# A change to a kernel

A Trainium2 kernel in Tile. Each change is traced through the code before it is run; then its result is given, and at the end why.

## The inputs

From the reference program:

~~~python
D_MODEL = 1024
BATCH = 1
SEQ = 2048
DEPTH = 1
PLE_DIM = 256
RWKV_HEAD_DIM = 64
RWKV_WIDTH = D_MODEL // 2
RWKV_HEADS = RWKV_WIDTH // RWKV_HEAD_DIM
DECAY_LORA = 64
AAA_LORA = 64
GATE_LORA = 128
POOL_WINDOWS = (2, 4, 8, 16)
POOL_GROUPS = len(POOL_WINDOWS)
POOL_WIDTH = D_MODEL // 2
POOL_GROUP_DIM = POOL_WIDTH // POOL_GROUPS
N_BRANCHES = 2
D_FF = 4 * D_MODEL
RMS_EPS = 1e-6
GN_EPS = 64e-5
L2_EPS = 1e-12
RWKV_COLS = 3 * RWKV_WIDTH + DECAY_LORA + AAA_LORA + GATE_LORA
GATE_COLS = N_BRANCHES * D_MODEL
D_IN = RWKV_COLS + POOL_WIDTH + GATE_COLS
kernel_name = "hybrid_rwkv7_multipool_gated"
_first_inputs = setup_inputs
~~~

The reference program's inputs, by name, type and shape:

~~~text
x: float32 [1, 2048, 1024]
p: float32 [1, 1, 2048, 256]
g_mix: float32 [1, 1024]
w_in: float32 [1, 1024, 4352]
mu_shift: float32 [1, 1792]
w0: float32 [1, 512]
w_decay_up: float32 [1, 64, 512]
a0: float32 [1, 512]
w_aaa_up: float32 [1, 64, 512]
w_gate_up: float32 [1, 128, 512]
k_k: float32 [1, 512]
k_a: float32 [1, 512]
r_k: float32 [1, 8, 64]
ln_x_w: float32 [1, 512]
ln_x_b: float32 [1, 512]
pool_w: float32 [1, 4, 128, 128]
pool_scale: float32 [1, 512]
b_gates: float32 [1, 2048]
w_out_a: float32 [1, 512, 1024]
w_out_b: float32 [1, 512, 1024]
w_o: float32 [1, 1024, 1024]
g_mlp: float32 [1, 1024]
w_ff1: float32 [1, 1024, 4096]
w_ff2: float32 [1, 4096, 1024]
g_ple: float32 [1, 1024]
w_ple_gate: float32 [1, 1024, 1024]
w_ple_proj: float32 [1, 256, 1024]
g_final: float32 [1024]
~~~

## The kernel

This version passes the check below.

~~~python
import math
from contextlib import ExitStack
import numpy as np
import concourse.bass as bass
import concourse.tile as tile
from concourse import mybir
from concourse._compat import with_exitstack
F32 = mybir.dt.float32
FR = mybir.dt.float32r
BF16 = mybir.dt.bfloat16
I32 = mybir.dt.int32
AF = mybir.ActivationFunctionType
ALU = mybir.AluOpType
AX = mybir.AxisListType
P = 128
T = 2048
D = 1024
DFF = 4096
RW = 512
NPAIR = 4
L = 64
NP = 2
NG = NPAIR // NP
UT = 128
NC = UT // L
PC = NP * NC
SUB = 32
NSPLIT = P // (2 * 2 * PC)
MCOL = SUB // NSPLIT
TB = 512
NB = T // TB
WINS = (2, 4, 8, 16)
C0 = math.exp(-0.5)
MAGIC = 1597463007.0
TC_KW = dict(schedule_with_timeline_sim=True)
C_ID, C_BO = 0, 128
C_MN, C_MS, C_MI = 256, 320, 384
C_PS, C_IS = 448, 512
C_HS = 576
C_SM = 578
C_X0 = C_SM + NP * UT
C_CNT = C_X0 + MCOL * SUB
C_TOT = C_CNT + 64
def shape_constants():
    c = np.zeros((P, C_TOT), np.float32)
    i = np.arange(P)
    c[:, C_ID:C_ID + P] = np.eye(P)
    s = (i % L)[:, None]
    t = np.arange(L)[None, :]
    c[:, C_MN:C_MN + L] = -1.0 * (s < t)
    c[:, C_MS:C_MS + L] = s < t
    c[:, C_MI:C_MI + L] = s <= t
    c[:, C_IS:C_IS + L] = s == t
    c[:, C_PS:C_PS + L] = (s == t) - 1.0 / L
    c[:, C_BO:C_BO + P] = (i[:, None] // L) == (i[None, :] // L)
    c[:, C_HS] = i < L
    c[:, C_HS + 1] = i >= L
    c[:, C_SM:C_SM + NP * UT] = (np.arange(NP * UT) % L != 0)[None, :]
    for q in range(P):
        for m in range(MCOL):
            c[q, C_X0 + m * SUB + (q % NSPLIT) * MCOL + m] = -1.0
    for g, w in enumerate(WINS):
        cnt = np.minimum(np.arange(16) + 1, w).astype(np.float32)
        c[:, C_CNT + g * 16:C_CNT + (g + 1) * 16] = (np.float32(w) / cnt)[None, :]
    return c
class VecPack:
    def __init__(self):
        self.rows = 0
        self.at = {}
    def add(self, name, n):
        self.at[name] = self.rows
        self.rows += n
@with_exitstack
def hybrid_kernel(ctx, tc, consts, x, p, g_mix, w_in, mu_shift, w0, w_decay_up, a0, w_aaa_up,
                  w_gate_up, k_k, k_a, r_k, ln_x_w, ln_x_b, pool_w, pool_scale, b_gates,
                  w_out_a, w_out_b, w_o, g_mlp, w_ff1, w_ff2, g_ple, w_ple_gate, w_ple_proj,
                  g_final, out, stop=None, dbg=None):
    nc = tc.nc
    PE, ACT, DVE, POOL, SP = nc.tensor, nc.scalar, nc.vector, nc.gpsimd, nc.sync
    xv = x[0]
    pv = p[0, 0]
    outv = out[0]
    dram = ctx.enter_context(tc.tile_pool(name="dram", bufs=1, space=bass.MemoryType.DRAM))
    zD = dram.tile([P, 14, T], F32, name="zD")
    thD = dram.tile([P, 8, T], F32, name="thD")
    mbD = dram.tile([P, 8, T], F32, name="mbD")
    yaD = dram.tile([P, NPAIR, T], F32, name="yaD")
    x1D = dram.tile([T, D], F32, name="x1D")
    const = ctx.enter_context(tc.tile_pool(name="const", bufs=1))
    psum = ctx.enter_context(tc.tile_pool(name="psum", bufs=1, space=bass.MemoryType.PSUM))
    def dps():
        return psum.tile([P, 512], F32, name="d", tag="d", bufs=4)
    ident = const.tile([P, P], F32, name="ident")
    SP.dma_start(out=ident, in_=consts[:, C_ID:C_ID + P])
    clock = [0.0]
    def mm(out_, lhsT, rhs, start, stop, **kw):
        n = 1
        for d in rhs.shape[1:]:
            n *= d
        clock[0] += max(0.107, n * (4 if rhs.dtype == F32 else 1) / 2370.0)
        PE.matmul(out_, lhsT, rhs, start=start, stop=stop, **kw)
    def tr(out_, in_, idn):
        clock[0] += 0.109
        PE.transpose(out_, in_, idn)
    def bcast_row(pool, vec, name, **kw):
        t = pool.tile([P, D], F32, name=name, **kw)
        SP.dma_start(out=t, in_=vec.unsqueeze(0).broadcast_to([P, D]))
        return t
    def rsqrt(pool, src, n, tag, iters=3):
        y = pool.tile([P, n], F32, name=f"rs_y{tag}", bufs=2)
        h = pool.tile([P, n], F32, name=f"rs_h{tag}", bufs=2)
        q = pool.tile([P, n], F32, name=f"rs_q{tag}", bufs=2)
        DVE.tensor_scalar(y.bitcast(I32), src.bitcast(I32), 1, None, op0=ALU.logical_shift_right)
        DVE.tensor_scalar(y.bitcast(I32), y.bitcast(I32), -1.0, MAGIC, op0=ALU.mult, op1=ALU.add)
        DVE.tensor_scalar(h, src, -0.5, None, op0=ALU.mult)
        for _ in range(iters):
            DVE.tensor_tensor(q, y, y, ALU.mult)
            DVE.tensor_tensor(q, q, h, ALU.mult)
            DVE.scalar_tensor_tensor(y, q, 1.5, y, op0=ALU.add, op1=ALU.mult)
        return y
    def norm_tile(pool, xt, gbc, xn, tag):
        junk = pool.tile([P, D], BF16, name="junk", bufs=1)
        ss = pool.tile([P, 1], F32, name="nss", bufs=2)
        ACT.activation(out=junk, in_=xt, func=AF.Square, accum_out=ss)
        ms = pool.tile([P, 1], F32, name="nms", bufs=2)
        DVE.tensor_scalar(ms, ss, 1.0 / D, 1e-6, op0=ALU.mult, op1=ALU.add)
        r = rsqrt(pool, ms, 1, "n")
        DVE.scalar_tensor_tensor(xn, xt, r[:, 0:1], gbc, op0=ALU.mult, op1=ALU.mult)
    def transpose_split(xn, hT, col):
        for half in range(2):
            pt = dps()
            for k in range(4):
                kk = half * 4 + k
                tr(pt[:, k * P:(k + 1) * P], xn[:, kk * P:(kk + 1) * P], ident)
            pv3 = pt.rearrange("p (k t) -> p k t", t=P)
            hi = hT[:, 0, half * 4:half * 4 + 4, col:col + P]
            ACT.copy(out=hi, in_=pv3)
            DVE.tensor_tensor(hT[:, 1, half * 4:half * 4 + 4, col:col + P], pv3, hi.bitcast(F32), ALU.subtract)
    def mm3(ps, st, mv, first, last):
        mm(ps, st[0], mv[0], first, False)
        mm(ps, st[0], mv[1], False, False)
        mm(ps, st[1], mv[0], False, last)
    with ExitStack() as c1:
        const = c1.enter_context(tc.tile_pool(name="const1", bufs=1))
        cst = const.tile([P, C_TOT], F32, name="cst")
        SP.dma_start(out=cst, in_=consts)
        bones = cst[:, C_BO:C_BO + P]
        hsel = cst[:, C_HS:C_HS + 2]
        smask = cst[:, C_SM:C_SM + NP * UT]
        x0t = cst[:, C_X0:C_X0 + MCOL * SUB]
        istk = cst[:, C_IS:C_IS + L]
        pstk = cst[:, C_PS:C_PS + L]
        mneg, mstr, minc = (cst[:, o:o + L] for o in (C_MN, C_MS, C_MI))
        fg = c1.enter_context(tc.tile_pool(name="fg", bufs=1))
        rw = c1.enter_context(tc.tile_pool(name="rw", bufs=1))
        vp = VecPack()
        vecs = [("mu", mu_shift, 14), ("w0", w0, 4), ("a0", a0, 4), ("kk", k_k, 4), ("ka", k_a, 4),
                ("rk", r_k.rearrange("a h n -> a (h n)"), 4), ("lnw", ln_x_w, 4), ("lnb", ln_x_b, 4),
                ("ps", pool_scale, 4), ("bg", b_gates, 16)]
        for nm, ap, n in vecs:
            vp.add(nm, n)
        NV = vp.rows
        vrow = fg.tile([NV, P], F32, name="vrow", tag="t2k", bufs=5)
        for nm, ap, n in vecs:
            o = vp.at[nm]
            SP.dma_start(out=vrow[o:o + n, :], in_=ap[0].rearrange("(c p) -> c p", p=P))
        vps = dps()
        PE.transpose(vps[:, 0:NV], vrow, ident[0:NV, 0:NV])
        vec = const.tile([P, NV + 28], F32, name="vec")
        ACT.copy(out=vec[:, 0:NV], in_=vps[:, 0:NV])
        def col(nm, j=0, n=1):
            o = vp.at[nm] + j
            return vec[:, o:o + n]
        DVE.tensor_scalar(vec[:, NV:NV + 4], col("w0", 0, 4), 0.5, None, op0=ALU.mult)
        DVE.tensor_scalar(vec[:, NV + 4:NV + 8], col("a0", 0, 4), 0.5, None, op0=ALU.mult)
        DVE.tensor_scalar(vec[:, NV + 8:NV + 12], col("ka", 0, 4), -1.0, 1.0, op0=ALU.mult, op1=ALU.add)
        DVE.tensor_scalar(vec[:, NV + 12:NV + 28], col("bg", 0, 16), 0.5, None, op0=ALU.mult)
        w0h = vec[:, NV:NV + 4]
        a0h = vec[:, NV + 4:NV + 8]
        ka1 = vec[:, NV + 8:NV + 12]
        bgh = vec[:, NV + 12:NV + 28]
        wda = const.tile([P, RW], F32, name="wda")
        SP.dma_start(out=wda[0:64, :], in_=w_decay_up[0])
        SP.dma_start(out=wda[64:128, :], in_=w_aaa_up[0])
        wgu = const.tile([P, RW], F32, name="wgu")
        SP.dma_start(out=wgu, in_=w_gate_up[0])
        plw = const.tile([P, 4, P], F32, name="plw")
        SP.dma_start(out=plw, in_=pool_w[0].rearrange("g i o -> i g o"))
        rkbd = const.tile([P, NPAIR, P], F32, name="rkbd")
        for j in range(NPAIR):
            DVE.tensor_scalar(rkbd[:, j, :], bones, col("rk", j), None, op0=ALU.mult)
        gbc = bcast_row(const, g_mix[0], "gmix")
        carry = const.tile([P, 4, 15], F32, name="carry")
        POOL.memset(carry, 0.0)
        def static(shape, name, n, zero=True):
            r = []
            for i in range(n):
                t = rw.tile(shape, F32, name=f"{name}{i}")
                if zero:
                    POOL.memset(t, 0.0)
                r.append(t)
            return r
        lw_s = static([P, P], "lw", 1)
        la_s = static([P, P], "la", 1)
        bd = {}
        for nm, n in (("bdb", 1), ("bdk", 1), ("bdv", 1), ("al", 2), ("rho", 2), ("Bt", 2), ("Ct", 2), ("Dt", 2),
                      ("aof", 2), ("xd", 2), ("ybd", 1)):
            bd[nm] = static([P, PC, P], nm, n)
        e_s = static([P, PC, L + 1], "E", 1, zero=False)
        for t in e_s:
            POOL.memset(t[:, :, 0:1], 1.0)
        state = {}
        for g in range(NG):
            s = rw.tile([P, NP, L], F32, name="S", tag=f"S{g}", bufs=2)
            POOL.memset(s, 0.0)
            state[g] = s
        def wtile(src, k, n):
            raw = fg.tile([P, 1024], F32, name="wr", tag="wr", bufs=2)
            rv = raw[:, 0:k * n].rearrange("p (k n) -> p k n", n=n)
            SP.dma_start(out=rv, in_=src)
            wf = fg.tile([P, 2, 1024], FR, name="wf", tag="wf", bufs=3)
            hi = wf[:, 0, 0:k * n]
            ACT.copy(out=hi, in_=raw[:, 0:k * n])
            DVE.tensor_tensor(wf[:, 1, 0:k * n], raw[:, 0:k * n], hi.bitcast(F32), ALU.subtract)
            return wf.rearrange("p s (k n) -> p s k n", n=n)
        def t2k(shape=(P, 512), name="t2k"):
            return fg.tile(list(shape), F32, name=name, tag="t2k", bufs=5)
        winv = w_in[0].rearrange("(k p) c -> p k c", p=P)
        zorder = []
        for g in range(NG):
            for base in (0, 512, 1024):
                for j in range(NP):
                    zorder.append(base // P + g * NP + j)
        zorder += [12, 13]
        mug = const.tile([P, NG, 3 * NP + 2], F32, name="mug")
        for g in range(NG):
            for i in range(3):
                DVE.tensor_copy(mug[:, g, i * NP:(i + 1) * NP], col("mu", zorder[g * 3 * NP + i * NP], NP))
            DVE.tensor_copy(mug[:, g, 3 * NP:], col("mu", 12, 2))
        z_done = [False] * NB
        r_left = [TB // UT * NG] * NB
        def stage_A(b):
            t0 = b * TB
            hT = fg.tile([P, 2, 8, TB], FR, name="hT", tag="big", bufs=1)
            for j in range(4):
                xt = fg.tile([P, D], F32, name="xt", tag="xt", bufs=2)
                SP.dma_start(out=xt, in_=xv[t0 + j * P:t0 + (j + 1) * P, :])
                norm_tile(fg, xt, gbc, xt, "m")
                transpose_split(xt, hT, j * P)
                yield
            def proj(ps, c0):
                wf = wtile(winv[:, :, c0:c0 + P], 8, P)
                for k in range(8):
                    mm3(ps, (wf[:, 0, k, :], wf[:, 1, k, :]), (hT[:, 0, k, :], hT[:, 1, k, :]), k == 0, k == 7)
                    yield
            for zi, m in sorted(enumerate(zorder), key=lambda e: (-1 if e[0] >= 12 else e[0])):
                ps = dps()
                yield from proj(ps, m * P)
                ze = t2k()
                ACT.copy(out=ze, in_=ps)
                SP.dma_start(out=zD[:, zi, t0:t0 + TB], in_=ze)
            z_done[b] = True
            mx = fg.tile([P, 2, 4, TB], FR, name="mx", tag="yx", bufs=1)
            def pool_tail(g, pd):
                ps2 = dps()
                mm(ps2, plw[:, g, :], pd, True, True)
                ACT.activation(out=mx[:, 0, g, :], in_=ps2, func=AF.Copy, scale=col("ps", g))
                DVE.scalar_tensor_tensor(mx[:, 1, g, :], ps2, col("ps", g), mx[:, 0, g, :].bitcast(F32),
                                         op0=ALU.mult, op1=ALU.subtract)
            pend = None
            for g, w in enumerate(WINS):
                ps = dps()
                yield from proj(ps, 1792 + g * P)
                W = 15 + TB
                zp = fg.tile([P, W], F32, name="zp", tag="pl", bufs=3)
                POOL.tensor_copy(zp[:, 0:15], carry[:, g, :])
                ACT.copy(out=zp[:, 15:W], in_=ps)
                POOL.tensor_copy(carry[:, g, :], zp[:, TB:W])
                cur, lo, sh = zp, 0, 1
                while sh < w:
                    lo += sh
                    nx = fg.tile([P, W], F32, name="zs", tag="pl", bufs=3)
                    POOL.tensor_tensor(nx[:, lo:W], cur[:, lo:W], cur[:, lo - sh:W - sh], ALU.add)
                    cur, sh = nx, sh * 2
                if b == 0:
                    POOL.tensor_tensor(cur[:, 15:31], cur[:, 15:31], cst[:, C_CNT + g * 16:C_CNT + (g + 1) * 16],
                                       ALU.mult)
                pd = t2k()
                DVE.scalar_tensor_tensor(pd, cur[:, 15:W], 1.0 / w, zp[:, 15:W], op0=ALU.mult, op1=ALU.subtract)
                if pend is not None:
                    pool_tail(*pend)
                    yield
                pend = (g, pd)
            wbv = w_out_b[0].rearrange("(k p) c -> p k c", p=P)
            wob = None
            for m in range(8):
                ps = dps()
                yield from proj(ps, 2304 + m * P)
                th = t2k()
                ACT.activation(out=th, in_=ps, func=AF.Tanh, bias=bgh[:, m:m + 1], scale=0.5)
                SP.dma_start(out=thD[:, m, t0:t0 + TB], in_=th)
                if m == 0:
                    pool_tail(*pend)
                    yield
                ps = dps()
                yield from proj(ps, 3328 + m * P)
                th = t2k()
                ACT.activation(out=th, in_=ps, func=AF.Tanh, bias=bgh[:, 8 + m:9 + m], scale=0.5)
                if m % 2 == 0:
                    wob = wtile(wbv[:, :, m * P:(m + 2) * P], 4, 2 * P)
                ps = dps()
                sl = slice((m % 2) * P, (m % 2 + 1) * P)
                for k in range(4):
                    mm3(ps, (wob[:, 0, k, sl], wob[:, 1, k, sl]), (mx[:, 0, k, :], mx[:, 1, k, :]), k == 0, k == 3)
                    yield
                mb = t2k()
                DVE.scalar_tensor_tensor(mb, th, 1.0, ps, op0=ALU.add, op1=ALU.mult)
                SP.dma_start(out=mbD[:, m, t0:t0 + TB], in_=mb)
        def stage_B(b):
            yield lambda: r_left[b] == 0
            t0 = b * TB
            ya = fg.tile([P, 2, 4, TB], FR, name="ya", tag="yx", bufs=1)
            for k in range(4):
                yt = t2k()
                SP.dma_start(out=yt, in_=yaD[:, k, t0:t0 + TB])
                ACT.copy(out=ya[:, 0, k, :], in_=yt)
                DVE.tensor_tensor(ya[:, 1, k, :], yt, ya[:, 0, k, :].bitcast(F32), ALU.subtract)
            mg = fg.tile([P, 2, 8, TB], FR, name="mg", tag="big", bufs=1)
            wav = w_out_a[0].rearrange("(k p) c -> p k c", p=P)
            woa = None
            for m in range(8):
                if m % 2 == 0:
                    woa = wtile(wav[:, :, m * P:(m + 2) * P], 4, 2 * P)
                ps = dps()
                sl = slice((m % 2) * P, (m % 2 + 1) * P)
                for k in range(4):
                    mm3(ps, (woa[:, 0, k, sl], woa[:, 1, k, sl]), (ya[:, 0, k, :], ya[:, 1, k, :]), k == 0, k == 3)
                    yield
                th = t2k()
                SP.dma_start(out=th, in_=thD[:, m, t0:t0 + TB])
                mb = t2k()
                SP.dma_start(out=mb, in_=mbD[:, m, t0:t0 + TB])
                DVE.scalar_tensor_tensor(th, th, 1.0, ps, op0=ALU.add, op1=ALU.mult)
                POOL.tensor_tensor(th, th, mb, ALU.add)
                ACT.activation(out=mg[:, 0, m, :], in_=th, func=AF.Copy, scale=0.5)
                DVE.scalar_tensor_tensor(mg[:, 1, m, :], th, 0.5, mg[:, 0, m, :].bitcast(F32),
                                         op0=ALU.mult, op1=ALU.subtract)
            wov = w_o[0].rearrange("(k p) c -> p k c", p=P)
            for n in range(2):
                pss = [dps() for _ in range(4)]
                for kq in range(4):
                    wf = wtile(wov[:, 2 * kq:2 * kq + 2, n * 512:(n + 1) * 512], 2, 512)
                    for kk in range(2):
                        k = 2 * kq + kk
                        for j in range(4):
                            ts = slice(j * P, (j + 1) * P)
                            mm3(pss[j], (mg[:, 0, k, ts], mg[:, 1, k, ts]), (wf[:, 0, kk, :], wf[:, 1, kk, :]),
                                k == 0, k == 7)
                            yield
                for j in range(4):
                    rows = slice(t0 + j * P, t0 + (j + 1) * P)
                    xr = t2k()
                    SP.dma_start(out=xr, in_=xv[rows, n * 512:(n + 1) * 512])
                    DVE.tensor_tensor(xr, xr, pss[j], ALU.add)
                    SP.dma_start(out=x1D[rows, n * 512:(n + 1) * 512], in_=xr)
        def rps():
            return psum.tile([P, 512], F32, name="rp", tag="rp", bufs=1)
        def cps():
            return psum.tile([P, 512], F32, name="rc", tag="rc", bufs=3)
        aD = [dram.tile([4 * PC, SUB, SUB], F32, name=f"aD{i}") for i in range(2)]
        xD = [dram.tile([4 * PC, SUB, SUB], F32, name=f"xD{i}") for i in range(2)]
        W1 = NP * UT
        nz = 3 * NP
        HOP = 1.6
        def v3(t, w=UT):
            return t.rearrange("p (n t) -> p n t", t=w)
        def pq(t):
            return t.rearrange("p (q t) -> p q t", t=L)
        def wt(name, bufs=1, w=W1):
            return rw.tile([P, w], F32, name=name, bufs=bufs)
        hps = [slice(0, L), slice(L, P)]
        carried = {}
        def prep(i):
            u, g = divmod(i, NG)
            par = i % 2
            t0 = u * UT
            zb = rw.tile([P, nz + 2, UT + 1], F32, name="zb", bufs=1)
            if u == 0:
                POOL.memset(zb[:, :, 0:1], 0.0)
                SP.dma_start(out=zb[:, 0:nz, 1:UT + 1], in_=zD[:, g * nz:(g + 1) * nz, 0:UT])
                SP.dma_start(out=zb[:, nz:nz + 2, 1:UT + 1], in_=zD[:, 12:14, 0:UT])
            else:
                SP.dma_start(out=zb[:, 0:nz, :], in_=zD[:, g * nz:(g + 1) * nz, t0 - 1:t0 + UT])
                SP.dma_start(out=zb[:, nz:nz + 2, :], in_=zD[:, 12:14, t0 - 1:t0 + UT])
            zs = rw.tile([P, nz + 2, UT], F32, name="zs", bufs=1)
            DVE.tensor_tensor(zs, zb[:, :, 0:UT], zb[:, :, 1:UT + 1], ALU.subtract)
            POOL.tensor_tensor(zs, zs, mug[:, g, :].unsqueeze(2).broadcast_to([P, nz + 2, UT]), ALU.mult)
            DVE.tensor_tensor(zs, zs, zb[:, :, 1:UT + 1], ALU.add)
            r_ = zs[:, 0:NP, :]
            k_ = zs[:, NP:2 * NP, :]
            v_ = zs[:, 2 * NP:3 * NP, :]
            lw, la = lw_s[0], la_s[0]
            ACT.activation(out=lw[0:64, :], in_=zs[0:64, nz, :], func=AF.Tanh)
            ACT.copy(out=la[64:128, :], in_=zs[64:128, nz, :])
            sg = wt("sg", 1, UT)
            ACT.activation(out=sg, in_=zs[:, nz + 1, :], func=AF.Tanh, scale=0.5)
            DVE.tensor_scalar(sg, sg, 0.5, 0.5, op0=ALU.mult, op1=ALU.add)
            bdv = bd["bdv"][0]
            for hp in hps:
                ACT.copy(out=bdv[hp, :, hp].rearrange("p (n c) t -> p n c t", c=NC),
                         in_=v_[hp].rearrange("p n (c t) -> p n c t", t=L))
            kx = wt("kx")
            for j in range(NP):
                POOL.tensor_scalar(kx[:, j * UT:(j + 1) * UT], k_[:, j, :], col("kk", g * NP + j), None, op0=ALU.mult)
            sq = wt("sqrd")
            ACT.activation(out=sq, in_=kx, func=AF.Square)
            yield 12.0
            sw = wt("sw")
            aa = wt("aa")
            gg = wt("gg", 3)
            for which, dst in ((0, sw), (1, aa), (2, gg)):
                ps = rps()
                for j in range(NP):
                    pj = g * NP + j
                    wsrc = wgu if which == 2 else wda
                    mv = (lw, la, sg)[which]
                    mm(ps[:, j * UT:(j + 1) * UT], wsrc[:, pj * P:(pj + 1) * P], mv, True, True)
                if which == 2:
                    ACT.copy(out=gg, in_=ps[:, 0:W1])
                else:
                    for j in range(NP):
                        pj = g * NP + j
                        ACT.activation(out=dst[:, j * UT:(j + 1) * UT], in_=ps[:, j * UT:(j + 1) * UT], func=AF.Tanh,
                                       bias=(w0h, a0h)[which][:, pj:pj + 1], scale=0.5)
                    DVE.tensor_scalar(dst, dst, 0.5, 0.5, op0=ALU.mult, op1=ALU.add)
                yield HOP
            cs = wt("cs")
            DVE.tensor_tensor_scan(cs, smask, sw, 0.0, op0=ALU.mult, op1=ALU.add)
            E = e_s[0]
            ACT.activation(out=E[:, :, 1:L + 1], in_=pq(cs), func=AF.Exp, scale=-C0)
            Ei = cs
            ACT.activation(out=Ei, in_=cs, func=AF.Exp, scale=C0)
            ps = rps()
            for j in range(NP):
                mm(ps[:, 2 * j:2 * j + 2], sq[:, j * UT:(j + 1) * UT], hsel, True, True)
            ss = wt("kss", 2, 2 * NP)
            DVE.tensor_scalar(ss, ps[:, 0:2 * NP], 1e-24, None, op0=ALU.max)
            ri = rsqrt(rw, ss, 2 * NP, "k")
            rd = wt("sqrd")
            POOL.tensor_copy(rd.rearrange("p (h n) -> p h n", n=L), ri.unsqueeze(2).broadcast_to([P, 2 * NP, L]))
            k2 = wt("k2")
            for j in range(NP):
                pj = g * NP + j
                POOL.tensor_scalar(k2[:, j * UT:(j + 1) * UT], aa[:, j * UT:(j + 1) * UT], col("ka", pj),
                                   ka1[:, pj:pj + 1], op0=ALU.mult, op1=ALU.add)
            POOL.tensor_tensor(v3(k2), v3(k2), k_, ALU.mult)
            rk2 = wt("rk2")
            POOL.tensor_tensor(v3(rk2), v3(k2), r_, ALU.mult)
            POOL.tensor_tensor(aa, aa, Ei, ALU.mult)
            AR = rw.tile([P, PC, P], F32, name="AR", bufs=1)
            POOL.tensor_tensor(AR[:, :, L:P], r_.rearrange("p n (c t) -> p n c t", t=L).rearrange("p n c t -> p (n c) t"),
                               E[:, :, 1:L + 1], ALU.mult)
            bdb, bdk = bd["bdb"][0], bd["bdk"][0]
            al, rho = bd["al"][par], bd["rho"][par]
            dl = wt("dl", 2, PC)
            POOL.tensor_copy(dl.unsqueeze(2), E[:, :, L:L + 1])
            for hp in hps:
                DVE.tensor_tensor(bdk[hp, :, hp], pq(k2)[hp], pq(Ei)[hp], ALU.mult)
            yield 6.0
            yield lambda: counts["chain_done"] >= i - 1
            for hp in hps:
                ACT.copy(out=rho[hp, :, hp], in_=AR[hp, :, L:P])
            V = rw.tile([P, PC, L], F32, name="V", bufs=2)
            ps = rps()
            for q in range(PC):
                mm(ps[:, q * L:(q + 1) * L], bdv[:, q, :], pstk, True, True)
            ACT.copy(out=V, in_=pq(ps[:, 0:W1]))
            yield HOP
            ps = rps()
            for j in range(NP):
                mm(ps[:, j * UT:(j + 1) * UT], rkbd[:, g * NP + j, :], rk2[:, j * UT:(j + 1) * UT], True, True)
            bon = wt("bon", 2)
            DVE.tensor_tensor(v3(bon), v3(ps[:, 0:W1]), v_, ALU.mult)
            yield HOP
            ps = rps()
            for j in range(NP):
                tr(ps[:, j * UT:(j + 1) * UT], rd[:, j * P:(j + 1) * P], ident)
            kk = kx
            DVE.tensor_tensor(kk, kx, ps[:, 0:W1], ALU.mult)
            DVE.tensor_tensor(AR[:, :, 0:L], pq(kk), E[:, :, 0:L], ALU.mult)
            for hp in hps:
                DVE.tensor_tensor(bdb[hp, :, hp], pq(kk)[hp], pq(aa)[hp], ALU.mult)
            for hp in hps:
                POOL.tensor_copy(al[hp, :, hp], AR[hp, :, 0:L])
            yield 2.8
            Ct, Bt, Dt, aof, xd = (bd[n][par] for n in ("Ct", "Bt", "Dt", "aof", "xd"))
            def mbc(m, hp):
                return m[hp].unsqueeze(1).broadcast_to([L, PC, L])
            ps = rps()
            for q in range(PC):
                mm(ps[:, q * P:(q + 1) * P], bdb[:, q, :], AR[:, q, :], True, True)
            pv = v3(ps, P)
            Ast = rw.tile([P, PC, L], F32, name="Ast", bufs=1)
            DVE.tensor_tensor(Ast, pv[:, :, 0:L], mneg.unsqueeze(1).broadcast_to([P, PC, L]), ALU.mult)
            ad, xdr = aD[par], xD[par]
            for h in range(2):
                for d in range(2):
                    hd = h * 2 + d
                    rows = slice(h * L + d * SUB, h * L + (d + 1) * SUB)
                    SP.dma_start(out=ad[hd * PC:(hd + 1) * PC].rearrange("q s t -> s q t"),
                                 in_=Ast[rows, :, d * SUB:(d + 1) * SUB])
            for hp in hps:
                DVE.tensor_tensor(Ct[hp, :, hp], pv[hp, :, L:P], mbc(minc, hp), ALU.mult)
            for h in range(2):
                POOL.tensor_copy(aof[h * L:h * L + SUB, :, h * L + SUB:(h + 1) * L], Ast[h * L:h * L + SUB, :, SUB:L])
            yield 2.4
            ps = rps()
            for q in range(PC):
                mm(ps[:, q * P:(q + 1) * P], bdk[:, q, :], AR[:, q, :], True, True)
            pv = v3(ps, P)
            for hp in hps:
                DVE.tensor_tensor(Bt[hp, :, hp], pv[hp, :, 0:L], mbc(mstr, hp), ALU.mult)
                DVE.tensor_tensor(Dt[hp, :, hp], pv[hp, :, L:P], mbc(minc, hp), ALU.mult)
            yield 2.4
            nat = []
            for nm, src in (("Bn", bdb), ("Kn", bdk)):
                ps = rps()
                for q in range(PC):
                    tr(ps[:, q * P:(q + 1) * P], src[:, q, :], ident)
                t = rw.tile([P, PC, P], F32, name=nm, bufs=2)
                ACT.copy(out=t, in_=v3(ps, P))
                nat.append(t)
                yield HOP
            Bn, Kn = nat
            At = rw.tile([P, SUB, SUB], F32, name="At", bufs=1)
            Atf = At.rearrange("p s t -> p (s t)")
            SP.dma_start(out=Atf, in_=ad.rearrange("q s t -> q (s t)").unsqueeze(1).broadcast_to(
                [4 * PC, NSPLIT, SUB * SUB]))
            DVE.memset(Atf[:, 0:SUB * SUB:SUB + 1], 1.0)
            Xt = rw.tile([P, MCOL, SUB], F32, name="Xt", bufs=1)
            POOL.tensor_copy(Xt.rearrange("p m i -> p (m i)"), x0t)
            tmp = rw.tile([P, MCOL, SUB], F32, name="Xtmp", bufs=1)
            for r in range(1, SUB):
                DVE.tensor_tensor(tmp[:, :, 0:r + 1], Xt[:, :, 0:r + 1],
                                  At[:, 0:r + 1, r].unsqueeze(1).broadcast_to([P, MCOL, r + 1]), ALU.mult)
                DVE.tensor_reduce(Xt[:, :, r:r + 1], tmp[:, :, 0:r + 1], AX.X, ALU.add)
            SP.dma_start(out=xdr.rearrange("q (k m) i -> (q k) (m i)", m=MCOL), in_=Xt.rearrange("p m i -> p (m i)"))
            for h in range(2):
                for d in range(2):
                    hd = h * 2 + d
                    lo = h * L + d * SUB
                    SP.dma_start(out=xd[lo:lo + SUB, :, lo:lo + SUB],
                                 in_=xdr[hd * PC:(hd + 1) * PC].rearrange("q j i -> j q i"))
            carried[i] = dict(dl=dl, al=al, rho=rho, Bt=Bt, Ct=Ct, Dt=Dt, aof=aof, xd=xd, V=V, Bn=Bn, Kn=Kn, gg=gg, bon=bon)
        def chain(i):
            u, g = divmod(i, NG)
            c_ = carried[i]
            dl, V, xd, aof = c_["dl"], c_["V"], c_["xd"], c_["aof"]
            Y = rw.tile([P, NC, NP, L], F32, name="Y", bufs=2)
            c_["Y"] = Y
            S = state[g]
            W = NP * L
            for c in range(NC):
                qs = [(j, j * NC + c, slice(j * L, (j + 1) * L)) for j in range(NP)]
                ps = cps()
                for j, q, sl in qs:
                    mm(ps[:, sl], c_["Bt"][:, q, :], V[:, q, :], True, False)
                    mm(ps[:, sl], c_["al"][:, q, :], S[:, j, :], False, True)
                Tn = wt("Tn", 1, W)
                ACT.copy(out=Tn, in_=ps[:, 0:W])
                yield HOP
                up = cps()
                for j, q, sl in qs:
                    mm(up[:, sl], xd[:, q, :], Tn[:, sl], j == 0, False, skip_group_check=True)
                Ua = wt("Ua", 1, W)
                ACT.copy(out=Ua, in_=up[:, 0:W])
                yield HOP
                ps = cps()
                for j, q, sl in qs:
                    mm(ps[:, sl], aof[:, q, :], Ua[:, sl], True, True)
                V1 = wt("V1", 1, W)
                ACT.activation(out=V1, in_=ps[:, 0:W], func=AF.Copy, scale=-1.0)
                yield HOP
                for j, q, sl in qs:
                    mm(up[:, sl], xd[:, q, :], V1[:, sl], False, j == NP - 1, skip_group_check=True)
                U = wt("U", 1, W)
                ACT.copy(out=U, in_=up[:, 0:W])
                yield HOP
                ps = cps()
                for j, q, sl in qs:
                    mm(ps[:, sl], c_["Kn"][:, q, :], V[:, q, :], True, False)
                    mm(ps[:, sl], c_["Bn"][:, q, :], U[:, sl], False, True)
                Sn = rw.tile([P, NP, L], F32, name="S", tag=f"S{g}", bufs=2)
                DVE.tensor_tensor(Sn, pq(ps[:, 0:W]), S, ALU.add)
                DVE.tensor_tensor(Sn, Sn, dl.rearrange("p (n c) -> p n c", c=NC)[:, :, c:c + 1].broadcast_to(
                    [P, NP, L]), ALU.mult)
                py = cps()
                for j, q, sl in qs:
                    mm(py[:, sl], c_["rho"][:, q, :], S[:, j, :], True, False)
                    mm(py[:, sl], c_["Dt"][:, q, :], V[:, q, :], False, False)
                    mm(py[:, sl], c_["Ct"][:, q, :], U[:, sl], False, True)
                ACT.copy(out=Y[:, c], in_=pq(py[:, 0:W]))
                S = Sn
                yield HOP
            state[g] = S
        def gnorm(i):
            u, g = divmod(i, NG)
            c_ = carried.pop(i)
            Y = c_["Y"].rearrange("p c n t -> p (c n) t")
            sq = wt("sq2")
            sqv = pq(sq)
            POOL.tensor_tensor(sqv, Y, Y, ALU.mult)
            ss = wt("gss", 2, PC)
            DVE.tensor_reduce(ss.unsqueeze(2), sqv, AX.X, ALU.add)
            DVE.tensor_scalar(ss, ss, 1.0 / L, 64e-5, op0=ALU.mult, op1=ALU.add)
            ri = rsqrt(rw, ss, PC, "g")
            yb = bd["ybd"][0]
            for hp in hps:
                DVE.tensor_tensor(yb[hp, :, hp], Y[hp], ri[hp].unsqueeze(2).broadcast_to([L, PC, L]), ALU.mult)
            yield 7.0
            ps = rps()
            pv = v3(ps[:, 0:W1])
            for c in range(NC):
                for j in range(NP):
                    mm(pv[:, j, c * L:(c + 1) * L], yb[:, c * NP + j, :], istk, True, True)
            yo = wt("sq2")
            for j in range(NP):
                pj = g * NP + j
                ACT.activation(out=yo[:, j * UT:(j + 1) * UT], in_=pv[:, j, :], func=AF.Identity, scale=col("lnw", pj),
                               bias=col("lnb", pj))
            POOL.tensor_tensor(yo, yo, c_["bon"], ALU.add)
            POOL.tensor_tensor(yo, yo, c_["gg"], ALU.mult)
            SP.dma_start(out=yaD[:, g * NP:(g + 1) * NP, u * UT:(u + 1) * UT], in_=v3(yo))
            r_left[u * UT // TB] -= 1
        def dense():
            for f, b in ((stage_A, 0), (stage_A, 1), (stage_B, 0), (stage_A, 2), (stage_B, 1), (stage_A, 3),
                         (stage_B, 2), (stage_B, 3)):
                yield from f(b)
        NU = T // UT * NG
        INV = 30.0
        active = []
        counts = dict(prep=0, chain=0, prep_done=0, chain_done=0)
        chain_ready = {}
        def admit():
            kinds = [k for k, *_ in active]
            i = counts["prep"]
            if "prep" not in kinds and i < NU and z_done[i // NG * UT // TB] and i < counts["chain_done"] + 3:
                active.append(["prep", i, prep(i), clock[0] + (8.0 if i % (NG * TB // UT) == 0 else 0.0), None])
                counts["prep"] += 1
            i = counts["chain"]
            if "chain" not in kinds and i < counts["prep_done"]:
                active.append(["chain", i, chain(i), chain_ready[i], None])
                counts["chain"] += 1
        dg = dense()
        gate = None
        dense_on = True
        with tc.manual_schedule(engines={mybir.EngineType.PE}):
            while dense_on or active or counts["chain_done"] < NU:
                admit()
                ready = [a for a in active if a[3] <= clock[0] and (a[4] is None or a[4]())]
                if ready:
                    a = min(ready, key=lambda a: (a[0] != "chain", a[3]))
                    a[4] = None
                    try:
                        with tc.high_priority():
                            lat = next(a[2])
                        if callable(lat):
                            a[4], lat = lat, 0.0
                        a[3] = clock[0] + lat
                    except StopIteration:
                        active.remove(a)
                        if a[0] == "prep":
                            counts["prep_done"] += 1
                            chain_ready[a[1]] = clock[0] + INV
                        elif a[0] == "chain":
                            counts["chain_done"] += 1
                            active.append(["gnorm", a[1], gnorm(a[1]), clock[0], None])
                    continue
                if dense_on and (gate is None or gate()):
                    gate = None
                    try:
                        gate = next(dg)
                    except StopIteration:
                        dense_on = False
                    continue
                wait = [a[3] for a in active if a[4] is None or a[4]()]
                if wait:
                    clock[0] = max(clock[0], min(wait))
    TC = 1024
    NJ = TC // P
    F = 4
    with ExitStack() as c2:
        f2 = c2.enter_context(tc.tile_pool(name="f2", bufs=1))
        def wtile2(src, k, n, tag, bufs):
            raw = f2.tile([P, 1024], F32, name="wr", tag="wr", bufs=2)
            rv = raw[:, 0:k * n].rearrange("p (k n) -> p k n", n=n)
            SP.dma_start(out=rv, in_=src)
            wf = f2.tile([P, 2, 1024], FR, name="wf", tag=tag, bufs=bufs)
            hi = wf[:, 0, 0:k * n]
            ACT.copy(out=hi, in_=raw[:, 0:k * n])
            DVE.tensor_tensor(wf[:, 1, 0:k * n], raw[:, 0:k * n], hi.bitcast(F32), ALU.subtract)
            return wf.rearrange("p s (k n) -> p s k n", n=n)
        def tmp2():
            return f2.tile([P, 512], F32, name="t2", tag="t2", bufs=3)
        w1v = w_ff1[0].rearrange("(k p) c -> p k c", p=P)
        w2v = w_ff2[0].rearrange("(k p) c -> p k c", p=P)
        wgv = w_ple_gate[0].rearrange("(k p) c -> p k c", p=P)
        wpv = w_ple_proj[0].rearrange("(k p) c -> p k c", p=P)
        for blk in range(T // TC):
            t0 = blk * TC
            gb = bcast_row(f2, g_mlp[0], "gb", tag="gb", bufs=1)
            hT = f2.tile([P, 2, 8, TC], FR, name="hT2", tag="hT2", bufs=1)
            xa = [f2.tile([P, D], F32, name=f"xa{j}", tag=f"xa{j}", bufs=1) for j in range(NJ)]
            for j in range(NJ):
                SP.dma_start(out=xa[j], in_=x1D[t0 + j * P:t0 + (j + 1) * P, :])
                xn = f2.tile([P, D], F32, name="xn", tag="wr", bufs=2)
                norm_tile(f2, xa[j], gb, xn, "m")
                transpose_split(xn, hT, j * P)
            def ff1(m):
                wf = wtile2(w1v[:, :, m * P:(m + 1) * P], 8, P, "w1", 2)
                rt = f2.tile([P, 2, TC], FR, name="rt", tag="rt", bufs=F + 1)
                for hf in range(TC // 512):
                    cs = slice(hf * 512, (hf + 1) * 512)
                    ps = dps()
                    for k in range(8):
                        mm3(ps, (wf[:, 0, k, :], wf[:, 1, k, :]), (hT[:, 0, k, cs], hT[:, 1, k, cs]), k == 0, k == 7)
                    t = tmp2()
                    ACT.activation(out=t, in_=ps, func=AF.Relu)
                    DVE.tensor_tensor(t, t, ps, ALU.mult)
                    ACT.copy(out=rt[:, 0, cs], in_=t)
                    DVE.tensor_tensor(rt[:, 1, cs], t, rt[:, 0, cs].bitcast(F32), ALU.subtract)
                return rt
            nch = DFF // P // F
            rts = [ff1(m) for m in range(F)]
            for ch in range(nch):
                w2 = [wtile2(w2v[:, ch * F + k:ch * F + k + 1, :], 1, D, "w2", F) for k in range(F)]
                nxt = []
                if ch + 1 < nch:
                    nxt.append(ff1((ch + 1) * F))
                for j in range(NJ):
                    ts = slice(j * P, (j + 1) * P)
                    for n in range(2):
                        ns = slice(n * 512, (n + 1) * 512)
                        ps = dps()
                        for k in range(F):
                            mm3(ps, (rts[k][:, 0, ts], rts[k][:, 1, ts]), (w2[k][:, 0, 0, ns], w2[k][:, 1, 0, ns]),
                                k == 0, k == F - 1)
                        DVE.tensor_tensor(xa[j][:, ns], xa[j][:, ns], ps, ALU.add)
                if ch + 1 < nch:
                    nxt += [ff1((ch + 1) * F + m) for m in range(1, F)]
                rts = nxt
            gb = bcast_row(f2, g_ple[0], "gb", tag="gb", bufs=1)
            hT = f2.tile([P, 2, 8, TC], FR, name="hT2", tag="hT2", bufs=1)
            pT = [f2.tile([P, 2, TC], FR, name="rt", tag="rt", bufs=F + 1) for _ in range(2)]
            for j in range(NJ):
                xn = f2.tile([P, D], F32, name="xn", tag="wr", bufs=2)
                norm_tile(f2, xa[j], gb, xn, "m")
                transpose_split(xn, hT, j * P)
                pt = tmp2()
                SP.dma_start(out=pt[:, 0:256], in_=pv[t0 + j * P:t0 + (j + 1) * P, :])
                ps = dps()
                for k in range(2):
                    PE.transpose(ps[:, k * P:(k + 1) * P], pt[:, k * P:(k + 1) * P], ident)
                for k in range(2):
                    ts = slice(j * P, (j + 1) * P)
                    ACT.copy(out=pT[k][:, 0, ts], in_=ps[:, k * P:(k + 1) * P])
                    DVE.tensor_tensor(pT[k][:, 1, ts], ps[:, k * P:(k + 1) * P], pT[k][:, 0, ts].bitcast(F32), ALU.subtract)
            gb = bcast_row(f2, g_final, "gb", tag="gb", bufs=1)
            for n in range(2):
                ns = slice(n * 512, (n + 1) * 512)
                wg = [wtile2(wgv[:, 2 * k:2 * k + 2, ns], 2, 512, "w2", F) for k in range(4)]
                wp = wtile2(wpv[:, :, ns], 2, 512, "w1", 2)
                for j in range(NJ):
                    ts = slice(j * P, (j + 1) * P)
                    pg = dps()
                    for k in range(8):
                        mm3(pg, (hT[:, 0, k, ts], hT[:, 1, k, ts]), (wg[k // 2][:, 0, k % 2, :], wg[k // 2][:, 1, k % 2, :]),
                            k == 0, k == 7)
                    pp = dps()
                    for k in range(2):
                        mm3(pp, (pT[k][:, 0, ts], pT[k][:, 1, ts]), (wp[:, 0, k, :], wp[:, 1, k, :]), k == 0, k == 1)
                    t = tmp2()
                    ACT.activation(out=t, in_=pg, func=AF.Tanh, scale=0.5)
                    DVE.scalar_tensor_tensor(t, t, 1.0, pp, op0=ALU.add, op1=ALU.mult)
                    DVE.scalar_tensor_tensor(xa[j][:, ns], t, 0.5, xa[j][:, ns], op0=ALU.mult, op1=ALU.add)
                    if n == 1:
                        norm_tile(f2, xa[j], gb, xa[j], "m")
                        SP.dma_start(out=outv[t0 + j * P:t0 + (j + 1) * P, :], in_=xa[j])
_INS = ['x', 'p', 'g_mix', 'w_in', 'mu_shift', 'w0', 'w_decay_up', 'a0', 'w_aaa_up', 'w_gate_up', 'k_k', 'k_a',
        'r_k', 'ln_x_w', 'ln_x_b', 'pool_w', 'pool_scale', 'b_gates', 'w_out_a', 'w_out_b', 'w_o', 'g_mlp',
        'w_ff1', 'w_ff2', 'g_ple', 'w_ple_gate', 'w_ple_proj', 'g_final']
_OUTS = [((1, 2048, 1024), 'float32')]
def kernel(**inputs):
    import numpy as _np
    import concourse.bacc as _bacc
    import concourse.tile as _tile
    from concourse import mybir as _mybir
    from concourse.bass_utils import run_bass_kernel_spmd as _run
    nc = _bacc.Bacc("TRN2", target_bir_lowering=False, num_devices=1)
    arrays, args = {}, []
    cs = shape_constants()
    arrays["in_consts_dram"] = cs
    args.append(nc.dram_tensor("in_consts_dram", cs.shape, _mybir.dt.from_np(cs.dtype), kind="ExternalInput").ap())
    for name in _INS:
        a = _np.ascontiguousarray(inputs[name])
        arrays[f"in_{name}_dram"] = a
        args.append(nc.dram_tensor(f"in_{name}_dram", a.shape, _mybir.dt.from_np(a.dtype), kind="ExternalInput").ap())
    for i, (shape, dtype) in enumerate(_OUTS):
        dt = _mybir.dt.from_np(_np.dtype(dtype))
        args.append(nc.dram_tensor(f"out_{i}_dram", shape, dt, kind="ExternalOutput").ap())
    with _tile.TileContext(nc) as tc:
        hybrid_kernel(tc, *args)
    r = _run(nc, [arrays], core_ids=[0])
    got = tuple(r.results[0][f"out_{i}_dram"] for i in range(len(_OUTS)))
    return got[0]
~~~

## The check

Each version is built for the chip and then run in the instruction-level simulator with its race detector on. The run must end, and the outputs must be finite and agree with the reference within bounds. A version can fail by a data race, a semaphore race, a deadlock, NaN or inf, wrong values, a read of memory that it has not written, or a refusal by the build. The simulator fills memory that was never written with NaN and refuses most reads of bytes that still belong to an earlier tile. Tile gives a tile its slot at its first write; tiles of one tag take their slots in the order in which the code first writes them, while other ready work may be reordered; a deadlock over slots is found when the kernel is built.

## Change 1, to the kernel above

~~~diff
--- before.py
+++ after.py
@@ -118,8 +118,8 @@
             DVE.tensor_tensor(q, q, h, ALU.mult)
             DVE.scalar_tensor_tensor(y, q, 1.5, y, op0=ALU.add, op1=ALU.mult)
         return y
-    def norm_tile(pool, xt, gbc, xn, tag):
-        junk = pool.tile([P, D], BF16, name="junk", bufs=1)
+    def norm_tile(pool, xt, gbc, xn, junk_kw):
+        junk = pool.tile([P, D], BF16, name="junk", **junk_kw)
         ss = pool.tile([P, 1], F32, name="nss", bufs=2)
         ACT.activation(out=junk, in_=xt, func=AF.Square, accum_out=ss)
         ms = pool.tile([P, 1], F32, name="nms", bufs=2)
@@ -215,7 +215,7 @@
             POOL.memset(s, 0.0)
             state[g] = s
         def wtile(src, k, n):
-            raw = fg.tile([P, 1024], F32, name="wr", tag="wr", bufs=2)
+            raw = fg.tile([P, 1024], F32, name="wr", tag="wr", bufs=3)
             rv = raw[:, 0:k * n].rearrange("p (k n) -> p k n", n=n)
             SP.dma_start(out=rv, in_=src)
             wf = fg.tile([P, 2, 1024], FR, name="wf", tag="wf", bufs=3)
@@ -243,9 +243,9 @@
             t0 = b * TB
             hT = fg.tile([P, 2, 8, TB], FR, name="hT", tag="big", bufs=1)
             for j in range(4):
-                xt = fg.tile([P, D], F32, name="xt", tag="xt", bufs=2)
+                xt = fg.tile([P, D], F32, name="xt", tag="wr", bufs=3)
                 SP.dma_start(out=xt, in_=xv[t0 + j * P:t0 + (j + 1) * P, :])
-                norm_tile(fg, xt, gbc, xt, "m")
+                norm_tile(fg, xt, gbc, xt, dict(tag="t2k", bufs=5))
                 transpose_split(xt, hT, j * P)
                 yield
             def proj(ps, c0):
@@ -380,9 +380,8 @@
             return rw.tile([P, w], F32, name=name, bufs=bufs)
         hps = [slice(0, L), slice(L, P)]
         carried = {}
-        def prep(i):
+        def prep0(i):
             u, g = divmod(i, NG)
-            par = i % 2
             t0 = u * UT
             zb = rw.tile([P, nz + 2, UT + 1], F32, name="zb", bufs=1)
             if u == 0:
@@ -392,7 +391,7 @@
             else:
                 SP.dma_start(out=zb[:, 0:nz, :], in_=zD[:, g * nz:(g + 1) * nz, t0 - 1:t0 + UT])
                 SP.dma_start(out=zb[:, nz:nz + 2, :], in_=zD[:, 12:14, t0 - 1:t0 + UT])
-            zs = rw.tile([P, nz + 2, UT], F32, name="zs", bufs=1)
+            zs = rw.tile([P, nz + 2, UT], F32, name="zs", bufs=2)
             DVE.tensor_tensor(zs, zb[:, :, 0:UT], zb[:, :, 1:UT + 1], ALU.subtract)
             POOL.tensor_tensor(zs, zs, mug[:, g, :].unsqueeze(2).broadcast_to([P, nz + 2, UT]), ALU.mult)
             DVE.tensor_tensor(zs, zs, zb[:, :, 1:UT + 1], ALU.add)
@@ -405,16 +404,20 @@
             sg = wt("sg", 1, UT)
             ACT.activation(out=sg, in_=zs[:, nz + 1, :], func=AF.Tanh, scale=0.5)
             DVE.tensor_scalar(sg, sg, 0.5, 0.5, op0=ALU.mult, op1=ALU.add)
-            bdv = bd["bdv"][0]
-            for hp in hps:
-                ACT.copy(out=bdv[hp, :, hp].rearrange("p (n c) t -> p n c t", c=NC),
-                         in_=v_[hp].rearrange("p n (c t) -> p n c t", t=L))
-            kx = wt("kx")
+            kx = wt("kx", 2)
             for j in range(NP):
                 POOL.tensor_scalar(kx[:, j * UT:(j + 1) * UT], k_[:, j, :], col("kk", g * NP + j), None, op0=ALU.mult)
-            sq = wt("sqrd")
+            sq = wt("sq")
             ACT.activation(out=sq, in_=kx, func=AF.Square)
-            yield 12.0
+            return zs, sg, kx, sq
+        def prep(i):
+            u, g = divmod(i, NG)
+            par = i % 2
+            zs, sg, kx, sq = p0.pop(i)
+            r_ = zs[:, 0:NP, :]
+            k_ = zs[:, NP:2 * NP, :]
+            v_ = zs[:, 2 * NP:3 * NP, :]
+            lw, la = lw_s[0], la_s[0]
             sw = wt("sw")
             aa = wt("aa")
             gg = wt("gg", 3)
@@ -446,7 +449,7 @@
             ss = wt("kss", 2, 2 * NP)
             DVE.tensor_scalar(ss, ps[:, 0:2 * NP], 1e-24, None, op0=ALU.max)
             ri = rsqrt(rw, ss, 2 * NP, "k")
-            rd = wt("sqrd")
+            rd = wt("rd")
             POOL.tensor_copy(rd.rearrange("p (h n) -> p h n", n=L), ri.unsqueeze(2).broadcast_to([P, 2 * NP, L]))
             k2 = wt("k2")
             for j in range(NP):
@@ -470,6 +473,12 @@
             yield lambda: counts["chain_done"] >= i - 1
             for hp in hps:
                 ACT.copy(out=rho[hp, :, hp], in_=AR[hp, :, L:P])
+            bdv = bd["bdv"][0]
+            for hp in hps:
+                ACT.copy(out=bdv[hp, :, hp].rearrange("p (n c) t -> p n c t", c=NC),
+                         in_=v_[hp].rearrange("p n (c t) -> p n c t", t=L))
+            passed[0] = i
+            yield HOP
             V = rw.tile([P, PC, L], F32, name="V", bufs=2)
             ps = rps()
             for q in range(PC):
@@ -639,13 +648,22 @@
         NU = T // UT * NG
         INV = 30.0
         active = []
-        counts = dict(prep=0, chain=0, prep_done=0, chain_done=0)
+        counts = dict(p0=0, prep=0, chain=0, prep_done=0, chain_done=0)
         chain_ready = {}
+        p0 = {}
+        p0_ready = {}
+        passed = [-1]
         def admit():
             kinds = [k for k, *_ in active]
+            i = counts["p0"]
+            if i < NU and passed[0] >= i - 1 and i not in p0 and z_done[i // NG * UT // TB]:
+                with tc.high_priority():
+                    p0[i] = prep0(i)
+                p0_ready[i] = clock[0] + (18.0 if i % (NG * TB // UT) == 0 else 12.0)
+                counts["p0"] += 1
             i = counts["prep"]
-            if "prep" not in kinds and i < NU and z_done[i // NG * UT // TB] and i < counts["chain_done"] + 3:
-                active.append(["prep", i, prep(i), clock[0] + (8.0 if i % (NG * TB // UT) == 0 else 0.0), None])
+            if "prep" not in kinds and i in p0 and i < counts["chain_done"] + 3:
+                active.append(["prep", i, prep(i), p0_ready[i], None])
                 counts["prep"] += 1
             i = counts["chain"]
             if "chain" not in kinds and i < counts["prep_done"]:
@@ -714,7 +732,7 @@
             for j in range(NJ):
                 SP.dma_start(out=xa[j], in_=x1D[t0 + j * P:t0 + (j + 1) * P, :])
                 xn = f2.tile([P, D], F32, name="xn", tag="wr", bufs=2)
-                norm_tile(f2, xa[j], gb, xn, "m")
+                norm_tile(f2, xa[j], gb, xn, dict(tag="t2", bufs=3))
                 transpose_split(xn, hT, j * P)
             def ff1(m):
                 wf = wtile2(w1v[:, :, m * P:(m + 1) * P], 8, P, "w1", 2)
@@ -754,7 +772,7 @@
             pT = [f2.tile([P, 2, TC], FR, name="rt", tag="rt", bufs=F + 1) for _ in range(2)]
             for j in range(NJ):
                 xn = f2.tile([P, D], F32, name="xn", tag="wr", bufs=2)
-                norm_tile(f2, xa[j], gb, xn, "m")
+                norm_tile(f2, xa[j], gb, xn, dict(tag="t2", bufs=3))
                 transpose_split(xn, hT, j * P)
                 pt = tmp2()
                 SP.dma_start(out=pt[:, 0:256], in_=pv[t0 + j * P:t0 + (j + 1) * P, :])
@@ -784,7 +802,7 @@
                     DVE.scalar_tensor_tensor(t, t, 1.0, pp, op0=ALU.add, op1=ALU.mult)
                     DVE.scalar_tensor_tensor(xa[j][:, ns], t, 0.5, xa[j][:, ns], op0=ALU.mult, op1=ALU.add)
                     if n == 1:
-                        norm_tile(f2, xa[j], gb, xa[j], "m")
+                        norm_tile(f2, xa[j], gb, xa[j], dict(tag="t2", bufs=3))
                         SP.dma_start(out=outv[t0 + j * P:t0 + (j + 1) * P, :], in_=xa[j])
 _INS = ['x', 'p', 'g_mix', 'w_in', 'mu_shift', 'w0', 'w_decay_up', 'a0', 'w_aaa_up', 'w_gate_up', 'k_k', 'k_a',
         'r_k', 'ln_x_w', 'ln_x_b', 'pool_w', 'pool_scale', 'b_gates', 'w_out_a', 'w_out_b', 'w_o', 'g_mlp',
~~~

### Trace

1. The diff, in order.
   - `norm_tile` takes `junk_kw`; the junk tile moves to tag t2k (`fg`) or t2 (`f2`).
   - `wr` in `fg` goes from 2 to 3 buffers; `xt` joins it and its own tag disappears.
   - `prep` splits into `prep0` (loads, shift, lw/la/sg, kx, sq) and `prep`. `zs` and `kx` get 2 buffers, and `sqrd` becomes `sq` and `rd`.
   - The `bdv` copies move behind the `chain_done` gate, followed by `passed[0] = i` and `yield HOP`. The `yield 12.0` is gone.
   - `admit` issues `prep0` ahead of time and starts `prep` at `p0_ready[i]`.
   - Three `norm_tile` calls in the last phase pass tag t2 with 3 buffers.

2. Space. Per partition, `xt` frees 8192 bytes and junk 2048. Added are `wr` 4096, `zs` 8*128*4 = 4096, `kx` 1024, and one more 1024 for the `sq`/`rd` split. The net is 0 bytes. In `f2`, 2048 bytes are freed. A junk tile is 1024*2 = 2048 bytes, exactly a t2k or t2 slot.

3. Can junk or `xt` starve their shared tags? Junk is written by one ACTIVATE and never read, so it frees at once. `xt` lives until its transposes, and no `wtile` is requested while it is live within one `j` step. In the last loop `t` and junk make two t2 tiles out of three. This closes.

4. Names. `prep` pops `zs, sg, kx, sq` and redefines `r_`, `k_`, `v_`, `lw`, `la`, `par`. `p0` is a closure name bound before `admit` runs. `t0` is used only in `prep0`. Every moved read has a writer.

5. Is `lw`, `la`, `sg` or `sq` of unit i overwritten early? `prep0(i+1)` needs `passed[0] >= i`, which is set after the three lora matmuls and the `hsel` matmul are traced, so the writes come later in program order and Tile orders them. `zs` and `kx` of unit i are still read after `passed`, and the second buffer covers unit i+1. Unit i+2 needs `passed >= i+1`, which lies inside `prep(i+1)`, after `prep(i)` ended. `bdv` is written just before its only reader, the V matmuls. These close.

6. Timing of the generators matters, because the tracing order sets the PE order and the order of slots. Old waits in `prep`: before the gate 12 + 3*1.6 + 6 = 22.8; after it 1.6+1.6+2.8+2.4+2.4+1.6+1.6 = 14.0; total 36.8. New waits: before the gate 10.8; after it 15.6; total 26.4. `p0_ready` is passed + 12, earlier than the 15.6 left in `prep(i)`, so it does not delay `prep(i+1)` in mid-block.

7. Which tiles cross from `prep` into `gnorm`? `gg` has 3 buffers and `bon` has 2. For `gg`: `prep(i+3)` cannot start until `prep(i+2)` ended, at least 15.6 after `chain(i)` finished, and `gnorm(i)` reads `gg` about 7 after that. `gg` closes.

8. For `bon = wt("bon", 2)`: `bon(i)` is read in the second part of `gnorm(i)`, by `POOL.tensor_tensor(yo, yo, c_["bon"], ALU.add)`, after `yield 7.0`. `bon(i+2)` needs that slot. Is it traced before that read?
   Take i = 0 and set clock zero at the end of `prep(0)`. `chain(0)` becomes ready at `INV` = 30. It has ten HOPs (16.0) and about 40 matmuls of 64 F32 columns at 0.108 (4.3), so it ends near T = 50, or about 53 with dense pieces between hops.

9. Old pace: `prep(1)` takes 36.8 plus about 5.4 of matmuls, and `prep(2)` reaches the gate 22.8 plus about 1.5 later, near 67 before hop delays. `gnorm(0)` reads `bon(0)` near 58 to 61. The old `bon(2)` came after the read, so two buffers sufficed and `yield lambda: counts["chain_done"] >= i - 1` did not bind.

10. New pace: `prep(1)` takes 26.4 + 5.4 = 31.8, and `prep(2)` reaches the gate 10.8 + 1.5 later, near 44, or 49 to 51 with hop delays. That is before T, so the gate binds and opens at T, when `chain_done` becomes 1.
    At T, `gnorm(0)` is appended and traces its first part; its second part becomes ready near T + 7.
    At T, `prep(2)` traces the `rho` and `bdv` copies, yields 1.6, traces V (0.4 of matmuls), yields 1.6, and traces the `rkbd` matmuls and `bon(2)` near T + 4. That is before the second part of `gnorm(0)`, and even a gate reached a couple of units after T keeps this order.

11. Does that order merely delay, or block? `bon(0)` and `bon(1)` hold both slots; `bon(1)` is still needed by `gnorm(1)`. The write `DVE.tensor_tensor(v3(bon), v3(ps[:, 0:W1]), v_, ALU.mult)` waits for the release of `bon(0)`, and it is also the reader of its `ps`, the only slot of tag `rp` (`bufs=1`).
    Release of `bon(0)` needs `yo`, which needs the `istk` matmuls of `gnorm(0)` into a fresh `rps()`. That tile comes later in tag `rp`, so it waits until the `ps` of `bon(2)` is freed.
    The circle is: `bon(2)` write → `bon(0)` release → `gnorm(0)` matmuls → `rp` slot → `bon(2)` write. PE is also under `manual_schedule`, so its traced order puts the next `prep(2)` work ahead. Reordering on other engines cannot break it, since first writes within a tag keep code order.

12. Does `dl` (2 buffers, written before the gate) also block? Its POOL copy may wait for `chain(0)`, but no PE work of `chain(0)` depends on it and other ready POOL work can go ahead. It only delays.

13. Do the `admit` conditions hang the Python loop? `prep0(i+1)` follows `passed`, and the clock advances to the smallest waiting time. They do not.

14. Forecast: values and memory hold up on the page. The fault met first is the slot cycle between `bon` and `rp`, found at build. The uncertainty is the clock estimate; a margin of about 3 separates T + 4 from T + 7, and the gate binds by several units. A deadlock is the expected failure.

Verdict before the run: it deadlocks (chance of passing: 14 in 100).

### Result

The version deadlocked.

~~~text
DeadlockException: Deadlock detected!
Tile zb_3102 (needed by I-3103, InstDMACopy from kernel.py::392) is waiting for a slot of tag 'zb' (without tag= or offset=, a tile's tag is its name) of pool 'rw' (bufs=1); all of that tag's slots are held by zb_2481.
Tile zs_2484 (needed by I-2485, InstTensorTensor from kernel.py::395) is waiting for a slot of tag 'zs' (without tag= or offset=, a tile's tag is its name) of pool 'rw' (bufs=2); all of that tag's slots are held by zs_1512, zs_1992.
Tile Xt_2851 (needed by I-2852, InstTensorCopy from kernel.py::550) is waiting for a slot of tag 'Xt' (without tag= or offset=, a tile's tag is its name) of pool 'rw' (bufs=1); all of that tag's slots are held by Xt_2231.
Tile wf_2219 (needed by I-2220, InstTensorCopy from kernel.py::223) is waiting for a slot of tag 'wf' (without tag= or offset=, a tile's tag is its name) of pool 'fg' (bufs=3); all of that tag's slots are held by wf_1928, wf_2053, wf_2141.
Tile bon_2065 (needed by I-2066, InstTensorTensor from kernel.py::492) is waiting for a slot of tag 'bon' (without tag= or offset=, a tile's tag is its name) of pool 'rw' (bufs=2); all of that tag's slots are held by bon_1155, bon_1563.
Tile rp_2076 (needed by I-2077, InstMatmult from kernel.py::104) is waiting for a slot of tag 'rp' (without tag= or offset=, a tile's tag is its name) of pool 'psum' (bufs=1); all of that tag's slots are held by rp_2062.
Tile wr_2530 (needed by I-2531, InstDMACopy from kernel.py::220) is waiting for a slot of tag 'wr' (without tag= or offset=, a tile's tag is its name) of pool 'fg' (bufs=3); all of that tag's slots are held by wr_2217, wr_2407, wr_2438.
If the tiles on a line above must be live at the same time, raise bufs= for their tag or give some of them another tag.
  line 829, in kernel: with _tile.TileContext(nc) as tc:
~~~

## Trying a fix

Step 11 found this fault: `bon_2065` is unit 2's write, `bon_1155` and `bon_1563` hold both slots, and `rp_2062` is its input, which `rp_2076` awaits. The repair traces each `bon(i)` write after the finish of `gnorm(i-2)`, since a third buffer's 1024 bytes exceed the space left.

~~~diff
--- before.py
+++ after.py
@@ -486,4 +486,5 @@
             ACT.copy(out=V, in_=pq(ps[:, 0:W1]))
             yield HOP
+            yield lambda: counts["gnorm_done"] >= i - 1
             ps = rps()
             for j in range(NP):
@@ -642,4 +643,5 @@
             SP.dma_start(out=yaD[:, g * NP:(g + 1) * NP, u * UT:(u + 1) * UT], in_=v3(yo))
             r_left[u * UT // TB] -= 1
+            counts["gnorm_done"] += 1
         def dense():
             for f, b in ((stage_A, 0), (stage_A, 1), (stage_B, 0), (stage_A, 2), (stage_B, 1), (stage_A, 3),
@@ -649,5 +651,5 @@
         INV = 30.0
         active = []
-        counts = dict(p0=0, prep=0, chain=0, prep_done=0, chain_done=0)
+        counts = dict(p0=0, prep=0, chain=0, prep_done=0, chain_done=0, gnorm_done=0)
         chain_ready = {}
         p0 = {}
~~~

Before `bon(i)`, the last reader of `bon(i-2)` and its `rp` matmuls are now in the trace, whatever the clock estimate. No tile is added. `gnorm(i-2)` needs nothing from the waiting `prep(i)`, so the Python loop advances. `gg`, `V` and `Y` keep enough slots. A further slot cycle hidden by the first, perhaps around `wr` or `t2k`, is the remaining risk, judged small. Chance of passing: 84 in 100.

The patched version passed the check.

The pass bears out steps 8 to 11. It does not prove the order on any clock, nor that the first try's "unit 2's write" is right, an inference from tile numbers. The added wait cures the slot cycle; it was not run on a chip. It keeps the part of `prep(i)` from the bonus matmuls on behind `gnorm(i-2)` in the order of tracing; work on different engines may still overlap when it runs. The same wait orders reuse of `gg` and `Y`, so they need no further mend.

## Why change 1 failed

Tiles of one tag take slots in code order, so a write that also frees the single `rp` slot must not be traced before the last reader of the `bon` slot it needs, when that reader's path uses `rp` as well. The rule comes from how Tile gives out slots. Before the change only the slower `prep` kept that order, by the estimate of step 9; no counted bound did.

On a chip. The build stops while the instructions are being ordered, so no program exists and nothing reaches a chip.

The trace in hindsight. The deciding steps are 8 to 11: they name `bon`, the single `rp` slot and the order T + 4 before T + 7. Recounting gives 36.8, 26.4, ten HOPs, 40 matmuls at 0.108, and a net of 0 bytes, all as written.
The order of tracing rested on an estimated clock; the result settles that doubt for one `bon` write, and the patched version replaces the estimate with a count. Step 12's claim that `dl` only delays is consistent with the message, which lists no `dl` wait, and with the pass, which leaves `dl` as it was.

To carry over. When a change shortens or moves the yields of interleaved generators, recount each tile written in one and last read in another: check whether a counted bound makes its bufs cover the new tracing order. Where none does, see whether the path to the late reader needs anything that is held up behind the new write, such as a single PSUM slot that this write frees. If it does, the build deadlocks; if it does not, as with `dl` here, the write only waits.
